# A change to a kernel

A Trainium2 kernel in raw Bass. Each change is traced through the code before it is run; then its result is given, and at the end why.

## The inputs

From the reference program:

~~~python
D_MODEL = 1024
BATCH = 1
SEQ = 128
DEPTH = 4
DEC_BATCH = 1
DEC_SEQ = 128
PAST_LEN = 128
GRID_W = 64
N_MIXERS = 3
N_A = (DEPTH + 2) // 3
N_B = (DEPTH + 1) // 3
N_C = DEPTH // 3
NORM_EPS = 1e-6
D_FF = 256 * ((8 * D_MODEL // 3 + 255) // 256)
FFN_CONV = 3
ML_D_IN = 2 * D_MODEL
ML_HEADS = 4
ML_DK = ML_D_IN // (2 * ML_HEADS)
ML_DV = ML_D_IN // ML_HEADS
ML_CONV = 3
ML_CHUNK = 128
HEAD_DIM = 64
SWA_HEADS = D_MODEL // HEAD_DIM
SWA_KV = SWA_HEADS // 4
SWA_WINDOW = 128
Q_BLOCK = 128
ROPE_BASE = 10000.0
NA_HEADS = D_MODEL // HEAD_DIM
NA_KH = 8
NA_KW = 16
NEG_INF = -1e30
kernel_name = 'hybrid_mlstm_swa_natten_diffusion_step'
~~~

The reference program's inputs, by name, type and shape:

~~~text
x_prompt: float32 [1, 128, 1024]
x_sample: float32 [1, 128, 1024]
state_mlstm_C: float32 [1, 2, 2, 4, 256, 512]
state_mlstm_n: float32 [1, 2, 2, 4, 256]
state_mlstm_m: float32 [1, 2, 2, 4]
cache_swa_k: float32 [1, 1, 4, 128, 64]
cache_swa_v: float32 [1, 1, 4, 128, 64]
cache_na_k: float32 [1, 1, 16, 128, 64]
cache_na_v: float32 [1, 1, 16, 128, 64]
c: float32 [1, 1024]
c_ctx: float32 [1024]
ada_w: float32 [4, 1024, 6144]
ada_b: float32 [4, 6144]
norm_w: float32 [4, 2, 1024]
final_norm_w: float32 [1024]
ffn_w_up: float32 [4, 1024, 5632]
ffn_conv_w: float32 [4, 3, 5632]
ffn_conv_b: float32 [4, 5632]
ffn_w_down: float32 [4, 2816, 1024]
ml_w_up: float32 [2, 1024, 4096]
ml_conv_w: float32 [2, 3, 2048]
ml_conv_b: float32 [2, 2048]
ml_w_qk: float32 [2, 2048, 2048]
ml_w_v: float32 [2, 2048, 2048]
ml_w_gate: float32 [2, 2048, 16]
ml_b_gate: float32 [2, 16]
ml_norm_w: float32 [2, 2048]
ml_skip: float32 [2, 2048]
ml_w_down: float32 [2, 2048, 1024]
swa_w_qkv: float32 [1, 1024, 1536]
swa_sink: float32 [1, 16]
swa_w_o: float32 [1, 1024, 1024]
na_w_qkv: float32 [1, 1024, 3072]
na_rpb: float32 [1, 16, 15, 31]
na_w_o: float32 [1, 1024, 1024]
~~~

## The kernel

This version passes the check below. Parts that the changes do not touch are left out, as marked.

~~~python
import math
import numpy as np
import concourse.bass as bass
import concourse.mybir as mybir
F32 = mybir.dt.float32
F32R = mybir.dt.float32r
ALU = mybir.AluOpType
ACT = mybir.ActivationFunctionType
AX_X = mybir.AxisListType.X
P = 128
D = 1024
DEPTH = 4
T = 128
NS = 2
TOK = NS * T
KD = D // P
# ... lines 17 to 19 left out
DIN = 2 * D
KI = DIN // P
MH = 4
DK = DIN // (2 * MH)
DV = DIN // MH
HD = 64
NH = D // HD
KV = NH // 4
# ... lines 28 to 32 left out
SPL = 4
MIXER = ["mlstm", "swa", "na", "mlstm"]
ML_INDEX = {0: 0, 3: 1}
ADA_TILES = 24
# ... lines 37 to 48 stand in the diff
    COL[_name] = _at
    _at += _n
NSMALL = _at
NORM_FILL = {0: (0, 0, 2), **{q: (1, 1, 3) for q in range(1, 2 * DEPTH - 1)}, 1: (0, 1, 4)}
# ... lines 53 to 124 left out
POS = {tile: n for n, tile in enumerate(ORDER)}
ADAS = [tile for tile in ORDER if tile[0] == "ada"]
MAIN = [tile for tile in ORDER if tile[0] != "ada"]
INDEX = {tile: n for tiles in (MAIN, ADAS) for n, tile in enumerate(tiles)}
def mod_index(i, phase):
    return 3 * i + phase - ((i, phase) > (COLUMN_LAYER, 1))
def chunked(w, k0, nk, c0, nc):
    return w[k0 * P:(k0 + nk) * P, c0:c0 + nc].reshape(nk, P, nc).transpose(1, 0, 2).reshape(P, nk * nc)
def unit(u, nk):
    if nk == KD and u < 4 * nk:
# ... lines 135 to 141 left out
def units(w, t):
# ... lines 143 to 147 left out
    return np.concatenate(out, 1)
def host_tile(tile, w):
    kind, i = tile[0], tile[1]
    j = ML_INDEX.get(i, 0)
    if kind == "ada":
        p, k = divmod(tile[2], ADA_PHASE)
        rows = w["ada_w"][i][k * P:(k + 1) * P]
        return np.concatenate([rows[:, v * D:(v + 1) * D] for v in MOD_SOURCE[2 * p:2 * p + 2]], 1)
    if kind == "ml_x":
        return chunked(w["ml_w_up"][j], 0, 8, 256 * tile[2], 256)
    if kind == "ml_z":
        return chunked(w["ml_w_up"][j], 0, 8, DIN + 256 * tile[2], 256)
    if kind == "ml_qk":
        return chunked(w["ml_w_qk"][j], 8 * tile[3], 8, 256 * tile[2], 256)
    if kind == "ml_v":
        return chunked(w["ml_w_v"][j], 2 * tile[3], 2, 1024 * tile[2], 1024)
# ... lines 164 to 168 left out
    if kind == "q":
        return chunked(w["swa_w_qkv"][0], 4 * tile[3], 4, 512 * tile[2], 512)
    if kind == "kv":
        return chunked(w["swa_w_qkv"][0], 4 * tile[2], 4, 1024, 512)
    if kind == "qkv":
        return chunked(w["na_w_qkv"][0], 4 * tile[4], 4, 1024 * tile[2] + 512 * tile[3], 512)
    if kind == "o":
        return units(w["swa_w_o" if MIXER[i] == "swa" else "na_w_o"][0], tile[2])
    if kind == "ffn_up":
        return chunked(w["ffn_w_up"][i], 0, 8, 256 * tile[2], 256)
    return units(w["ffn_w_down"][i], tile[2])
HEAD_ORDER = [4 * g + p // 2 + 2 * (p % 2) for g in range(NH // 4) for p in range(4)]
def columns(v):
    return np.asarray(v).reshape(-1, P).T
def host_arrays(w):
    f = np.float32
    stream = np.empty((NT, P, TILE), f)
    for n, tile in enumerate(ORDER):
        stream[n] = host_tile(tile, w)
    small = np.zeros((P, NSMALL), f)
    def put(name, a, rows=P):
        a = np.asarray(a, f)
        small[:rows, COL[name]:COL[name] + a.shape[1]] = a
    r = np.arange(P)
    put("ident", np.eye(P))
    put("mask_f", np.where(r[:, None] <= r[None, :], 0.0, NEG))
    put("mask_b", np.where(r[:, None] >= r[None, :], 0.0, NEG))
    col = r % 64
    start = np.clip(col - 8, 0, 64 - 16)
    ok = (col[None, :] >= start[:, None]) & (col[None, :] < start[:, None] + 16)
    put("na_mask", np.where(ok, 0.0, NEG))
    put("ones", np.ones((P, 1)))
    inv = np.power(f(10000.0), -np.arange(16, dtype=f) / f(16))
    ang = np.stack([(r // 64).astype(f)[:, None] * inv, col.astype(f)[:, None] * inv], 1)
    cos, sin = np.cos(ang), np.sin(ang)
    put("cos", np.stack([cos, cos], 2).reshape(P, 64))
    put("sin", np.stack([-sin, sin], 2).reshape(P, 64))
# ... lines 206 to 209 left out
    put("ml_conv_b", columns(w["ml_conv_b"]))
    put("ml_norm_w", columns(w["ml_norm_w"]))
    put("ml_skip", columns(w["ml_skip"]))
    put("n0", columns(w["state_mlstm_n"][0]))
# ... lines 214 to 220 stand in the diff
    put("ada_c", np.concatenate([columns(w["ada_b"][COLUMN_LAYER].reshape(6, D)[v]) for v in MOD_SOURCE[2:4]], 1))
    ada_b = np.zeros((DEPTH, 4, 32, 3, ADA_N), f)
    ada_b[:, :, 0:NS] = w["ada_b"].reshape(DEPTH, 6, D)[:, MOD_SOURCE].reshape(DEPTH, 3, 4, 1, ADA_N).transpose(0, 2, 3, 1, 4)
    dq = np.arange(T)
    dr = (dq // 64)[None, :] - (dq // 64)[:, None] + 7
    dc = np.clip((dq % 64)[None, :] - (dq % 64)[:, None], -15, 15) + 15
    rpb = w["na_rpb"][0][HEAD_ORDER][:, dr, dc]
    return {
        "stream": stream, "small": small,
        "ada_cols": np.stack([np.ascontiguousarray(w["ada_w"][COLUMN_LAYER][:, v * D + g * P:v * D + (g + 1) * P].T)
                              for g in range(KD) for v in MOD_SOURCE[2:4]]),
        "cond_rows": np.concatenate([w["c_ctx"].reshape(-1), w["c"][0].reshape(-1)]).reshape(16, P).astype(f),
# ... lines 233 to 239 stand in the diff
        "na_cache": np.concatenate([w["cache_na_k"][0, 0].transpose(1, 0, 2).reshape(T, D),
                                    w["cache_na_v"][0, 0].transpose(1, 0, 2).reshape(T, D)], 1),
    }
OUTPUTS = [("y_prompt", (1, T, D)), ("y_sample", (1, T, D)), ("new_C", (1, 2, 2, MH, DK, DV)),
           ("new_n", (1, 2, 2, MH, DK)), ("new_m", (1, 2, 2, MH)),
           ("swa_k", (1, 1, KV, T, HD)), ("swa_v", (1, 1, KV, T, HD)),
           ("na_k", (1, 1, NH, T, HD)), ("na_v", (1, 1, NH, T, HD))]
def build(nc, io):
    base = (nc.sbuf_base + 63) // 64 * 64
    KB = 1024
    def sb(name, cols, dt, at, rows=P):
        return nc.alloc_sbuf_tensor_at(name, [rows, cols], dt, offset=base + at)
    raw = [sb(f"raw{r}", TILE, F32, 8 * KB * r) for r in range(RAW)]
    spl_hi = [sb(f"spl_hi{r}", HALF, F32R, 32 * KB + 4 * KB * r) for r in range(SPL)]
    spl_lo = [sb(f"spl_lo{r}", HALF, F32R, 48 * KB + 4 * KB * r) for r in range(SPL)]
    x = sb("x", KD * TOK, F32, 64 * KB)
    H = sb("H", 2 * KD * TOK, F32R, 72 * KB)
# ... lines 257 to 262 stand in the diff
    B_both = B[:, :].rearrange("p (e k t) -> p k e t", e=2, t=TOK)
    XCS = sb("XCS", KI * TOK, F32, rX)
    v = sb("v", NS * DIN, F32, rB)
    ST = sb("ST", MH * TOK, F32, rB + 16 * KB)
# ... lines 267 to 269 left out
    stage_a = [rT + 8 * KB, rB + 24 * KB]
    E, Pw, Em, den = ([sb(f"{name}{b}", 2 * TOK, F32, stage_a[b] + 2 * KB * o) for b in range(2)]
                      for o, name in enumerate(("E", "Pw", "Em", "den")))
    qs_hi = sb("qs_hi", 4 * T, F32R, rT + 8 * KB)
    qs_lo = sb("qs_lo", 4 * T, F32R, rT + 10 * KB)
    kw = [sb(f"kw{b}", 2 * DK, F32, rT + 12 * KB + 2 * KB * b) for b in range(2)]
    kw += [kw[0], sb("kw3", 2 * DK, F32, rB + 16 * KB)]
    hn = sb("hn", NS * DV, F32, rW + 4 * KB)
    xa = sb("xa", KD * TOK, F32, rT)
# ... lines 279 to 287 stand in the diff
    ow = [sb(f"ow{b}", 2 * TOK, F32, rW + 4 * KB + 2 * KB * b) for b in range(2)]
    cond_all = sb("cond_all", NS * D, F32, rB + 12 * KB)
    product = sb("product", D, F32, rB + 20 * KB)
    column = [sb(f"column{b}", D, F32, rB + 24 * KB + 4 * KB * b) for b in range(2)]
# ... lines 292 to 296 left out
    tg, tv, sg, gt = ([sb(f"{name}{b}", 2 * TOK, F32, rX + 4 * KB * o + 2 * KB * b) for b in range(2)]
                      for o, name in enumerate(("tg", "tv", "sg", "gt")))
    up = [sb(f"up{b}", 2 * TOK, F32, rW + 2 * KB * b) for b in range(3)]
    G = sb("G", 4 * NJ * TOK, F32R, rA)
    qrow = sb("qrow", NS * D, F32, rA)
    krow = sb("krow", NS * D, F32, rA + 8 * KB)
    vrow = sb("vrow", NS * D, F32, rA + 16 * KB)
    rope_t = sb("rope_t", 512, F32, rA + 28 * KB)
    rope_u = sb("rope_u", 512, F32, rA + 30 * KB)
    qT = sb("qT", KD * TOK, F32, rB)
    kT = sb("kT", KD * 3 * T, F32, rB + 8 * KB)
    cache = sb("cache", 2 * D, F32, rB + 20 * KB)
    Ea = [sb("Ea0", 4 * T, F32, rA + 24 * KB), sb("Ea1", 4 * TOK, F32, rB + 28 * KB)]
    Sa = sb("Sa", 4 * TOK, F32, rX)
    PTa = [sb("PTa0", 4 * T, F32, rT + 8 * KB), sb("PTa1", 4 * TOK, F32, rX + 4 * KB)]
    O_hi = sb("O_hi", KD * TOK, F32R, rW)
    O_lo = sb("O_lo", KD * TOK, F32R, rA)
    bias = sb("bias", NH * T, F32, rX + 8 * KB)
    yrow = sb("yrow", NS * D, F32, rA + 8 * KB)
    at = 192 * KB
    def small_sb(name, cols, dt=F32, rows=P):
        nonlocal at
        t = sb(name, cols, dt, at, rows)
        at += (cols * 4 + 63) // 64 * 64
        return t
    small = small_sb("small", NSMALL)
    ada_b = small_sb("ada_b", 3 * ADA_N)
    mod_b = small_sb("mod_b", ADA_N)
    coef_a = small_sb("coef_a", KD * NS)
    coef_b = small_sb("coef_b", KD * NS)
    coef_g = [small_sb(f"coef_g{v}", KD * NS) for v in range(2)]
    cond = small_sb("cond", KD * NS)
    cond_wide = small_sb("cond_wide", KD * ADA_M)
    rstd = small_sb("rstd", NS)
    half_pow = small_sb("half_pow", NS)
    var = small_sb("var", NS)
    bn = small_sb("bn", NS * 6)
    mv = small_sb("mv", NS * 2)
    ccol = small_sb("ccol", NS * 36)
# ... lines 336 to 342 stand in the diff
    last_e = small_sb("last_e", 2 * MH)
    nsink = small_sb("nsink", NH)
    mx = small_sb("mx", 4)
    nm = small_sb("nm", 4)
    sums = small_sb("sums", 4)
    esink = small_sb("esink", 4)
    rsum = small_sb("rsum", 4)
    credit = small_sb("credit", 8)
# ... lines 351 to 353 left out
    ACC, UP, ADA_PS, MISC = ps[0:4], ps[4:6], ps[6], ps[7]
    SCORES = (UP[1], MISC)
    UPS = (two[2], two[0], two[1])
    ROWS = (UP[0], UP[1], ADA_PS, ACC[0])
    def sc(name, k=0, n=1, rows=P, r0=0):
        return small[r0:r0 + rows, COL[name] + k:COL[name] + k + n]
    ident = small[:, COL["ident"]:COL["ident"] + P]
# ... lines 361 to 364 left out
    def beside(t, g, e):
        return t[:, g * 1024:(g + 1) * 1024].rearrange("p (k e t) -> p k e t", e=2, t=TOK)[:, :, e]
    names = """raw0 raw1 raw2 raw3 hi_done lo_done half_used
        loads x_loaded cond_silu cond_zero cond_done ada_used dot_done column0 column1 condr_landed condr_silu condr_kept conda_landed misc_init
# ... lines 369 to 375 stand in the diff
        z_silu z_mul z_hi z_lo
        up_hi up_sum tg_done cg_half cg_done tv_done cv_half cv_done sg_done gt_done ghi_done glo_done
        cache_landed bias_landed row_a row_d row_k row_v roped tq_mm tq_a tq_d tk_mm tk_a tk_d kv_landed
        s_mm nm_done exp_done esink_in esink_done rsum_done pn_done pt_mm pt_a pt_d o_mm o_hi o_lo
        xa_done yt_mm yrow_a yrow_d y_landed""".split()
    S = {n: nc.alloc_semaphore(n) for n in names}
# ... lines 382 to 396 left out
    def split_lo(dve, n, halves=(0, 1)):
# ... lines 398 to 400 left out
        for h in halves:
            m = 2 * n + h
            dve.wait_ge(S["hi_done"], m + 1)
            dve.tensor_tensor(spl_lo[m % SPL][:, :], raw[r % RAW][:, h * HALF:(h + 1) * HALF],
                              spl_hi[m % SPL][:, :].bitcast(F32), ALU.subtract).then_inc(S["lo_done"], 1)
# ... lines 406 to 430 left out
    with nc.Block() as block:
# ... lines 432 to 461 left out
        def _(pe):
            def weights_stationary(n, chunk, k0, bank, first, last, norm=None):
                for h in range(2):
                    m = 2 * n + h
                    pe.wait_ge(S["lo_done"], m + 1)
                    for k in range(4):
                        if norm is not None and k % 2 == 0:
                            pe.wait_ge(S["h_done"], 4 * norm + 2 * h + k // 2 + 1)
                        for b in range(2):
                            c = slice(k * 256 + b * P, k * 256 + b * P + P)
                            w_hi, w_lo = spl_hi[m % SPL][:, c], spl_lo[m % SPL][:, c]
# ... lines 473 to 480 left out
            def queries_keys(n, k0, banks):
                for h in range(2):
                    m = 2 * n + h
                    pe.wait_ge(S["lo_done"], m + 1)
                    for k in range(4):
                        kk = k0 + 4 * h + k
                        blocks = [slice(k * 256 + b * P, k * 256 + b * P + P) for b in range(2)]
                        for b, c in enumerate(blocks):
                            pe.matmul(v3(banks[b][:, :], TOK), spl_hi[m % SPL][:, c], B_both[:, kk], start=kk == 0, stop=False,
                                      skip_group_check=True)
# ... lines 491 to 494 left out
            def wide_up(n, banks, norm=None):
                for h in range(2):
                    m = 2 * n + h
                    pe.wait_ge(S["lo_done"], m + 1)
                    for k in range(4):
# ... lines 500 to 506 left out
                        for b, c in enumerate(blocks):
                            mm = pe.matmul(banks[:, b * 512:b * 512 + TOK], spl_lo[m % SPL][:, c],
                                           H[:, kk * 512:kk * 512 + TOK], start=False, stop=kk == KD - 1,
                                           skip_group_check=True)
                    mm.then_inc(S["half_used"], 1)
            def rows_stationary(n, chunk, first, last, free=None):
                for h in range(2):
                    m = 2 * n + h
                    pe.wait_ge(S["lo_done"], m + 1)
                    for s in range(NS):
                        if first and h == 0:
                            free(s)
                        a_hi, a_lo = chunk(h, s)
# ... lines 520 to 527 left out
            def half_rows(tile, banks, h_base=None):
                t = tile[-1]
                for h in range(2):
# ... lines 531 to 534 left out
                    for k in range(2):
                        for s in range(NS):
                            a_hi, a_lo = both_of(H)(4 * t + 2 * h + k, s)
# ... lines 538 to 542 left out
            def project_wide(n0, t, nk, r, rows, chunk, ready):
                for h in range(2):
# ... lines 545 to 547 left out
                    for c in range(0, 8, 2):
# ... lines 549 to 552 left out
                        if pair < 3:
# ... lines 554 to 557 left out
                            for o, b in enumerate(blocks):
                                mm = pe.matmul(ps[2 * pair + o][:, 0:TOK], spl_lo[m % SPL][:, b], x_hi, start=False, stop=en,
                                               skip_group_check=True)
# ... lines 561 to 563 left out
                        for o, b in enumerate(blocks):
                            out = ACC[0][:, o * TOK:(o + 1) * TOK]
                            w_hi, w_lo = spl_hi[m % SPL][:, b], spl_lo[m % SPL][:, b]
                            pe.matmul(out, w_hi, x_hi, start=st and o == 0, stop=False, skip_group_check=True)
                            pe.matmul(out, w_hi, x_lo, start=False, stop=False, skip_group_check=True)
                            mm = pe.matmul(out, w_lo, x_hi, start=False, stop=en and o == 1, skip_group_check=True)
                    mm.then_inc(S["half_used"], 1)
            def project(n0, t, nk, chunk, ready=None, halves=(0, 1)):
                for h in halves:
# ... lines 573 to 576 left out
                    for c in range(8):
                        pair, k, o = unit(16 * t + 8 * h + c, nk)
                        w_hi, w_lo = (w[m % SPL][:, c * P:(c + 1) * P] for w in (spl_hi, spl_lo))
# ... lines 580 to 582 left out
                        pe.matmul(out, w_hi, x_hi, start=st, stop=False, skip_group_check=True)
                        pe.matmul(out, w_hi, x_lo, start=False, stop=False, skip_group_check=True)
                        mm = pe.matmul(out, w_lo, x_hi, start=False, stop=en, skip_group_check=True)
                    mm.then_inc(S["half_used"], 1)
            def ada(i, g):
# ... lines 588 to 592 left out
                for j in range(4):
                    mm = pe.matmul(ADA_PS[32 * j:32 * j + ADA_M, 0:ADA_N], cond_wide[:, k * ADA_M:(k + 1) * ADA_M],
                                   raw[r % RAW][:, j * ADA_N:(j + 1) * ADA_N], start=k == 0, stop=k == ADA_PHASE - 1,
                                   skip_group_check=True)
# ... lines 597 to 610 left out
            def both(hi, lo):
                return lambda k, s=None: (col(hi, k, s), col(lo, k, s))
            def both_of(t):
                return lambda k, s=None: (col(t, 2 * k, s), col(t, 2 * k + 1, s))
            def square_sums(q):
                pe.wait_ge(S["sqa_done"], 3 * (q + 1))
                for s in range(NS):
                    pe.matmul(MISC[:, s:s + 1], sqa[:, s * T:(s + 1) * T], sc("ones"), start=s == 0, stop=False,
                              skip_group_check=True)
                for c in range(2):
                    pe.wait_ge(S["sq_done"], 5 * q + 4 + c)
                    for s in range(NS):
                        mm = pe.matmul(MISC[:, s:s + 1], sq[1][:, c * TOK + s * T:c * TOK + (s + 1) * T], sc("ones"),
                                       start=False, stop=c == 1, skip_group_check=True)
                mm.then_inc(S["ssq_mm"], 1)
            def roots(q):
                pe.wait_ge(S["rstd_done"], q + 1)
                for s in range(NS):
                    mm = pe.matmul(MISC[:, TOK + s * T:TOK + (s + 1) * T], rstd[:, s:s + 1].to_broadcast([P, P]), ident,
                                   start=s == 0, stop=s == 1, skip_group_check=True)
# ... lines 631 to 649 left out
            def mlstm(i):
                j = ML_INDEX[i]
                n0 = INDEX["ml_x", i, 0]
                for t in range(8):
                    pe.wait_ge(S["conv_done"], 8 * j + t + 1)
# ... lines 655 to 668 stand in the diff
                for t in range(16):
# ... lines 670 to 675 stand in the diff
                        if hs in (0, 6):
                            pe.wait_ge(S["qk_sum"], 16 * j + (14, 16)[hs // 6])
                        for c in range(2):
                            mm = pe.matmul(ACC[b][:, (hs % 4) * T:(hs % 4 + 1) * T], col(K, 2 * h + c, s),
                                           col(Q, 2 * h + c, s), start=hs % 4 == 0 and c == 0, stop=c == 1,
                                           skip_group_check=True)
# ... lines 682 to 686 left out
                pe.wait_ge(S["row_dve"], ROW_DVE * j + ROW_C)
                for s in range(NS):
                    mm = pe.transpose(MISC[:, 36 * s:36 * s + 36], gc[0:36, s * T:(s + 1) * T], ident[0:36, 0:36])
                mm.then_inc(S["c_mm"], 1)
                n0 = INDEX["ml_v", i, 0, 0]
                for half in range(2):
# ... lines 693 to 699 left out
                    for t in range(8):
                        h, step = divmod(8 * half + t, 4)
                        rows_stationary(n0 + 8 * half + t, lambda k, s: both(A_hi, A_lo)(2 * t + k, s),
# ... lines 703 to 729 left out
                for t in range(8):
                    project_wide(n0, t, KI, 2 * i, lambda k: A_both[:, k], both(A_hi, A_lo), ready)
            def denominators(j, h):
# ... lines 733 to 737 left out
                pe.matmul(UP[0][:, :], sc("ones").to_broadcast([P, P]), Pw[h % 2][:, :], start=True, stop=False,
                          skip_group_check=True)
                for d in range(2):
                    for c in range(2):
                        o = 16 * j + (4 * d + h) * 2 + c
                        mm = pe.matmul(UP[0][:, (2 * d + 1) * T:(2 * d + 2) * T],
                                       sc("n0", o).to_broadcast([P, P]), state_queries(h, d)[:, c, :],
                                       start=False, stop=d == 1 and c == 1, skip_group_check=True)
                mm.then_inc(S["den_mm"], 1)
            def values(i, j, h):
# ... lines 748 to 751 left out
                pe.matmul(ACC[1][:, :], PT[:, h * TOK + T:(h + 1) * TOK], v[:, DIN + h * DV:DIN + (h + 1) * DV],
                          start=True, stop=False, skip_group_check=True)
                pe.wait_ge(S["qs_lo_done"], q + 1)
                for d in range(2):
                    m = 2 * n + d
                    pe.wait_ge(S["lo_done"], m + 1)
                    for c in range(2):
                        o = slice((2 * c + d) * T, (2 * c + d + 1) * T)
                        for a, w in ((qs_hi, spl_hi), (qs_hi, spl_lo), (qs_lo, spl_hi)):
                            mm = pe.matmul(ACC[1][:, :], a[:, o], w[m % SPL][:, c * DV:(c + 1) * DV], start=False,
                                           stop=d == 1 and c == 1 and a is qs_lo, skip_group_check=True)
                    mm.then_inc(S["half_used"], 1)
            def state(j, h, parts=range(4)):
# ... lines 765 to 768 left out
                for part in parts:
                    d, c = divmod(part, 2)
# ... lines 771 to 789 left out
            def attention(i):
                a = i - 1
                nb = 4 if a == 0 else 8
                A, B = (ACC[0], ACC[1]), (UP[1], MISC)
# ... lines 794 to 816 left out
                def scores(u):
# ... lines 818 to 822 left out
                    for p in range(4):
                        hd = HEAD_ORDER[4 * g + p]
                        r0 = HD * (hd % 2)
# ... lines 826 to 1052 left out
        def _(act):
            def copy(out, in_, sem, scale=1.0):
                act.activation(out, in_, ACT.Copy, scale=scale).then_inc(S[sem], 1)
# ... lines 1056 to 1071 left out
            def norm(q):
# ... lines 1073 to 1077 left out
                for g in range(4):
                    act.wait_ge(S["hf_done"], 4 * q + g + 1)
                    copy(beside(H, g, 0), v3(hf[g % 2][:, :], TOK), "hhi_done")
# ... lines 1081 to 1091 left out
            def part(t, base_):
                return t[:, base_ * 512:(base_ + 1) * 512]
            def mlstm(i):
                j = ML_INDEX[i]
                act.dma_start(wg_raw[:, :], io["w_gate"][j]).then_inc(S["wg_landed"], 16)
                n0 = INDEX["ml_x", i, 0]
                def silu_hi(t):
# ... lines 1099 to 1103 left out
                    copy(part(B_hi, t), ow[t % 2][:, :], "xc_hi")
                for t in range(8):
                    split_hi(act, n0 + t + 1)
                    tile_used(act, n0 + t)
                    copy(part(A_hi, t), UP[t % 2][:, :], "xm_hi")
                    for b in range(2):
                        w = COL["ml_conv_w"] + (3 * j + 1) * KI + 2 * t + b
                        c = COL["ml_conv_b"] + j * KI + 2 * t + b
                        act.activation(t1[t % 2][:, b * TOK:(b + 1) * TOK], UP[t % 2][:, b * TOK:(b + 1) * TOK],
                                       ACT.Identity, bias=small[:, c:c + 1],
# ... lines 1114 to 1135 stand in the diff
                        act.wait_ge(S["row_act"], ROW_ACT * j + 1)
                        act.activation(gA[0:36, :], gA[0:36, :], ACT.Ln, bias=1.0).then_inc(S["row_act"], 1)
                    if g == 3:
                        act.wait_ge(S["row_dve"], ROW_DVE * j + ROW_G)
# ... lines 1140 to 1145 stand in the diff
                             scale=DK ** -0.5)
                n0 += 8
                for g in range(4):
                    split_hi(act, n0 + 2 * g + 1)
                    split_hi(act, n0 + 2 * g + 2)
                    tile_used(act, n0 + 2 * g + 1)
                    for b in range(2):
                        copy(K[:, g * 512 + b * TOK:g * 512 + (b + 1) * TOK], ACC[g % 2 * 2 + b][:, 0:TOK], "qk_evac")
                    if g == 0:
                        act.wait_ge(S["row_dve"], ROW_DVE * j + ROW_RB)
                        act.wait_ge(S["row_act"], ROW_ACT * (j + 1))
# ... lines 1157 to 1165 left out
                for half in range(2):
# ... lines 1167 to 1176 left out
                    for c in range(2):
                        copy(v[:, half * 1024 + c * 512:half * 1024 + (c + 1) * 512], ACC[c][:, :], "v_evac_a")
# ... lines 1179 to 1182 left out
                def z_hi(t):
                    act.wait_ge(S["z_mul"], 2 + 8 * j + t + 1)
                    copy(part(A_hi, t), part(XCS, t), "z_hi")
                def queries(h):
                    if h:
                        tile_used(act, INDEX["ml_C", i, h - 1])
                    copy(qs_hi[:, :], Q[:, 2 * h * TOK:(2 * h + 2) * TOK], "qs_hi_done")
# ... lines 1190 to 1223 left out
                project(INDEX["ml_down", i, 0], 8, KI, 2 * i + 1)
# ... lines 1225 to 1234 left out
            def exps(j, h):
                q = 4 * j + h
                act.wait_ge(S["arg_done"], 2 * q + 2)
                for d in range(2):
                    for s in range(NS):
                        o = (2 * d + s) * T
                        act.activation(E[h % 2][:, o:o + T], E[h % 2][:, o:o + T], ACT.Exp,
                                       bias=ccol[:, 36 * s + 32 * d + h:36 * s + 32 * d + h + 1]
# ... lines 1243 to 1277 left out
            def attention(i):
# ... lines 1279 to 1356 left out
                else:
                    act.dma_start(bias[:, :], io["rpb"]).then_inc(S["bias_landed"], 16)
# ... lines 1359 to 1413 left out
            def ffn(i):
# ... lines 1415 to 1417 left out
                def taps(dst, u, blk, sem):
                    act.wait_ge(S["up_sum"], 2 * NJ * i + u + 1)
                    for b in range(2):
                        o, k = slice(b * TOK, (b + 1) * TOK), blk + u // 2 * 2 + b
                        act.activation(dst[:, o], up[u % 3][:, o], ACT.Identity, bias=small[:, b0 + k:b0 + k + 1],
                                       scale=small[:, w0 + k:w0 + k + 1]).then_inc(S[sem], 1)
# ... lines 1424 to 1455 left out
            act.dma_start(small[:, :], io["small"]).then_inc(S["loads"], 16)
# ... lines 1457 to 1459 left out
            act.activation(cond[:, :], sc("cond", 0, 2 * KD), ACT.Silu).then_inc(S["cond_silu"], 1)
# ... lines 1461 to 1470 left out
            for k, name in enumerate(("z_silu",)):
                act.activation(credit[0:1, 4 + k:5 + k], sc("ones", rows=1), ACT.Copy).then_inc(S[name], 2)
# ... lines 1473 to 1497 left out
        def _(dve):
# ... lines 1499 to 1552 left out
            def inverse_rms(q):
                link.wait()
                dve.wait_ge(S["ssq_mm"], q + 1)
                dve.tensor_scalar(var[:, :], MISC[:, 0:NS], 1.0, D * EPS, ALU.mult, ALU.add).then_inc(S["xvar_done"], 1)
                dve.wait_ge(S["rbc_mm"], q + 1)
            def normal(out, src, g):
                return dve.tensor_tensor(v3(out, TOK), v3(src[:, g * 512:(g + 1) * 512], TOK),
                                         MISC[:, TOK:2 * TOK].unsqueeze(1).to_broadcast([P, 2, TOK]), ALU.mult)
            def norm(q):
                if q:
                    inverse_rms(q)
                def h_lo(g):
                    dve.wait_ge(S["hhi_done"], 4 * q + g + 1)
                    dve.tensor_tensor(beside(H, g, 1), v3(hf[g % 2][:, :], TOK), beside(H, g, 0).bitcast(F32),
                                      ALU.subtract).then_inc(S["h_done"], 1)
# ... lines 1568 to 1581 left out
            def dot(i, u):
# ... lines 1583 to 1585 left out
                for s in range(NS):
                    o, done = (n * KD + g) * NS + s, 2 * u + s
# ... lines 1588 to 1606 left out
            def side_taps(dst, bank, blk, before, after, half_sem, half_base, done_sem):
# ... lines 1608 to 1611 left out
                for b, (d, p) in enumerate(views):
                    dve.scalar_tensor_tensor(d[:, :, 1:T], p[:, :, 0:T - 1], small[:, before + blk + b:before + blk + b + 1],
                                             d[:, :, 1:T], ALU.mult, ALU.add).then_inc(S[half_sem], 1)
                dve.wait_ge(S[half_sem], half_base)
                for b, (d, p) in enumerate(views):
                    ins = dve.scalar_tensor_tensor(d[:, :, 0:T - 1], p[:, :, 1:T],
                                                   small[:, after + blk + b:after + blk + b + 1],
                                                   d[:, :, 0:T - 1], ALU.mult, ALU.add)
                ins.then_inc(S[done_sem], 1)
            def part(t, base_):
                return t[:, base_ * 512:(base_ + 1) * 512]
            def mlstm(i):
                j = ML_INDEX[i]
                n0 = INDEX["ml_x", i, 0]
                w0 = COL["ml_conv_w"] + 3 * j * KI
                def xc_lo(t):
                    dve.wait_ge(S["xc_hi"], 8 * j + t + 1)
                    dve.tensor_tensor(part(B_lo, t), ow[t % 2][:, :], part(B_hi, t).bitcast(F32),
                                      ALU.subtract).then_inc(S["xc_lo"], 1)
                for t in range(8):
# ... lines 1632 to 1634 left out
                    dve.wait_ge(S["t1_done"], 2 * k + 2)
                    dve.tensor_tensor(part(A_lo, t), UP[t % 2][:, :], part(A_hi, t).bitcast(F32),
                                      ALU.subtract).then_inc(S["xm_lo"], 1)
                    side_taps(t1[t % 2], UP[t % 2], 2 * t, w0, w0 + 2 * KI, "conv_half",
# ... lines 1639 to 1648 stand in the diff
                        o = slice(g * 512 + b * TOK, g * 512 + (b + 1) * TOK)
                        dve.wait_ge(S["qk_evac"], 16 * j + 2 * done + b + 1)
                        dve.scalar_tensor_tensor(dst[:, o], ACC[g % 2 * 2 + b][:, TOK:2 * TOK], scale, dst[:, o], ALU.mult,
                                                 ALU.add).then_inc(S["qk_sum"], 1)
                n0 = INDEX["ml_qk", i, 0, 0]
                for g in range(4):
                    split_lo(dve, n0 + 2 * g + 1)
                    if g == 2 and i:
                        dve.wait_ge(S["dot_done"], 32)
                        for n, coef in enumerate(coef_g):
# ... lines 1659 to 1665 stand in the diff
                        dve.wait_ge(S["row_act"], ROW_ACT * j + 2)
                        row.wait()
                        row(dve.tensor_tensor(gM[0:36, :], gM[0:36, :], gA[0:36, :], ALU.subtract))
                        row.wait()
                        def scan(dst, src, add, op, initial):
                            for r0, step in ((0, 1), (32, -1)):
                                for s in range(NS):
                                    o = slice(s * T, (s + 1) * T)
                                    rows = slice(r0, r0 + MH)
                                    other = gz[rows, 0:T] if add else src[rows, o][:, ::step]
                                    init = initial(r0, s)
# ... lines 1677 to 1679 left out
                        scan(gb, gM, True, ALU.add, lambda r0, s: 0.0)
                        row(dve.tensor_tensor(gc[0:36, :], gI[0:36, :], gb[0:36, :], ALU.subtract))
                        row.wait()
                        scan(gG, gc, False, ALU.max,
                             lambda r0, s: sc("m0", j, rows=MH, r0=r0) if s else 0.0)
                        dve.wait_ge(S["xcs_done"], 2 + 8 * (j + 1))
                        row(dve.tensor_scalar(RB[0:36, 0:TOK], gG[0:36, :], -1.0, None, ALU.mult))
                        row(dve.scalar_tensor_tensor(RB[0:36, TOK:2 * TOK], gb[0:36, :], -1.0, gG[0:36, :],
                                                     ALU.mult, ALU.subtract))
# ... lines 1689 to 1691 left out
                        for r0, last in ((0, TOK + T - 1), (32, TOK)):
                            dve.tensor_scalar(m_out[r0:r0 + MH, :], RB[r0:r0 + MH, last:last + 1], -1.0, None,
# ... lines 1694 to 1703 left out
                dve.wait_ge(S["c_mm"], j + 1)
                row(dve.tensor_copy(ccol[:, :], MISC[:, 0:72]))
                assert row.n == ROW_DVE * (j + 1)
# ... lines 1707 to 1723 left out
                def z_mul(t):
                    dve.wait_ge(S["hc_done"], 4 * j + t // 2 + 1)
                    dve.wait_ge(S["z_silu"], 2 + 8 * j + t + 1)
                    dve.tensor_tensor(part(XCS, t), part(XCS, t), t1[t % 2][:, :], ALU.mult).then_inc(S["z_mul"], 1)
                def z_lo(t):
                    dve.wait_ge(S["z_hi"], 8 * j + t + 1)
                    dve.tensor_tensor(part(A_lo, t), part(XCS, t), part(A_hi, t).bitcast(F32),
                                      ALU.subtract).then_inc(S["z_lo"], 1)
# ... lines 1732 to 1801 left out
            def queries(j, h):
                q = 4 * j + h
                dve.wait_ge(S["qs_hi_done"], q + 1)
                dve.tensor_tensor(qs_lo[:, :], Q[:, 2 * h * TOK:(2 * h + 2) * TOK], qs_hi[:, :].bitcast(F32),
                                  ALU.subtract).then_inc(S["qs_lo_done"], 1)
            def head(i, j, h):
# ... lines 1808 to 1818 left out
                for s in range(NS):
                    dve.tensor_scalar(hn[:, s * DV:(s + 1) * DV], ACC[s][:, :], mv[:, 2 * s:2 * s + 1],
                                      rstd[:, s:s + 1], ALU.subtract, ALU.mult).then_inc(S["hn_done"], 1)
# ... lines 1822 to 1845 left out
            def attention(i):
# ... lines 1847 to 1859 left out
                def maxima(u):
# ... lines 1861 to 1878 left out
                    if a == 0:
# ... lines 1880 to 1882 left out
                        dve.tensor_tensor(esink[:, :], nm[:, :], nsink[:, 4 * g:4 * g + 4],
                                          ALU.subtract).then_inc(S["esink_in"], 1)
# ... lines 1885 to 1900 left out
                def attended(u):
                    g, s = u // 2, u % 2
                    dve.wait_ge(S["o_hi"], 8 * a + u + 1)
                    dve.tensor_tensor(out_pairs(O_lo, g, s), v3(UP[0][:, 0:TOK], T), out_pairs(O_hi, g, s).bitcast(F32),
                                      ALU.subtract).then_inc(S["o_lo"], 1)
# ... lines 1906 to 1914 left out
                    link(dve.tensor_scalar(nsink[:, :], sc("sink", 0, NH), -1.0, None, ALU.mult))
# ... lines 1916 to 2024 left out
            def ffn(i):
                n0 = INDEX["ffn_up", i, 0]
                w0 = COL["ffn_conv_w"] + 3 * i * FB
                def gated_lo(j):
                    dve.wait_ge(S["ghi_done"], NJ * i + j + 1)
                    dve.tensor_tensor(beside(G, j, 1), v3(gt[j % 2][:, :], TOK), beside(G, j, 0).bitcast(F32),
                                      ALU.subtract).then_inc(S["glo_done"], 1)
# ... lines 2032 to 2061 left out
                    link(dve.tensor_copy(v3(coef_a[:, :], NS), sc("final_w", 0, KD).unsqueeze(2)
                                         .to_broadcast([P, KD, NS])))
# ... lines 2064 to 2086 left out
            dve.tensor_scalar(var[:, :], MISC[:, 0:NS], 1.0, D * EPS, ALU.mult, ALU.add).then_inc(S["xvar_done"], 1)
# ... lines 2088 to 2166 left out
ROW_ABS, ROW_C, ROW_G, ROW_RB, ROW_DVE = 1, 8, 13, 14, 15
# ... lines 2168 to 2183 left out
~~~

## The check

Each version is built for the chip and then run in the instruction-level simulator with its race detector on. The run must end, and the outputs must be finite and agree with the reference within bounds. A version can fail by a data race, a semaphore race, a deadlock, NaN or inf, wrong values, a read of memory that it has not written, or a refusal by the build. The simulator fills memory that was never written with NaN and refuses most reads of bytes that still belong to an earlier tile.

## Change 1, to the kernel above

~~~diff
--- before.py
+++ after.py
@@ -37,12 +37,13 @@
 ADA_PHASE = 8
 ADA_M = 32
 ADA_N = 512
+GATE_M = 32
 SHIFT1, SCALE1, GATE1, GATE2, SHIFT2, SCALE2 = range(6)
 MOD_SOURCE = [0, 1, 2, 5, 3, 4]
 _SMALL = [("ident", 128), ("mask_f", 128), ("mask_b", 128), ("na_mask", 128), ("ones", 1), ("cos", 64),
           ("sin", 64), ("ffn_conv_w", DEPTH * 3 * FB), ("ffn_conv_b", DEPTH * FB), ("norm_w", DEPTH * 2 * KD),
           ("ml_conv_w", 2 * 3 * KI), ("ml_conv_b", 2 * KI), ("ml_norm_w", 2 * KI), ("ml_skip", 2 * KI),
-          ("n0", 2 * 16), ("m0", 2), ("b_gate", 2), ("sink", NH), ("final_w", KD), ("cond", 2 * KD), ("ada_c", 2 * KD)]
+          ("n0", 2 * 16), ("m0", 2), ("b_gate", 4), ("gate_sum", 72), ("sink", NH), ("final_w", KD), ("cond", 2 * KD), ("ada_c", 2 * KD)]
 COL = {}
 _at = 0
 for _name, _n in _SMALL:
@@ -214,7 +215,11 @@
     for j in range(2):
         small[0:MH, COL["m0"] + j] = w["state_mlstm_m"][0, j, 0]
         small[32:32 + MH, COL["m0"] + j] = w["state_mlstm_m"][0, j, 1]
-        small[0:16, COL["b_gate"] + j] = w["ml_b_gate"][j]
+        for k, r0 in enumerate((0, 0, 32, 32)):
+            small[r0:r0 + MH, COL["b_gate"] + 2 * j + k % 2] = w["ml_b_gate"][j][MH * k:MH * (k + 1)]
+    for k, r0 in enumerate((0, 0, 32, 32)):
+        for h in range(MH):
+            small[MH * k + h::32, COL["gate_sum"] + 36 * (k % 2) + r0 + h] = 1.0
     put("final_w", columns(w["final_norm_w"]))
     put("sink", np.broadcast_to(w["swa_sink"][0][HEAD_ORDER], (P, NH)))
     put("cond", np.stack([columns(w["c_ctx"]), columns(w["c"][0])], 2).reshape(P, 2 * KD))
@@ -233,7 +238,8 @@
         "x": np.concatenate([w["x_prompt"][0], w["x_sample"][0]], 0).T.reshape(KD, P, TOK).transpose(1, 0, 2)
              .reshape(P, KD * TOK),
         "ada_b": ada_b.reshape(DEPTH, P, 3 * ADA_N),
-        "w_gate": np.stack([chunked(w["ml_w_gate"][j], 0, KI, 0, 16) for j in range(2)]),
+        "w_gate": np.stack([chunked(np.pad(w["ml_w_gate"][j], ((0, 0), (0, GATE_M - 16))), 0, KI, 0, GATE_M)
+                            for j in range(2)]),
         "rpb": np.ascontiguousarray(rpb.transpose(1, 0, 2)).reshape(T, NH * T),
         "swa_cache": np.concatenate([np.repeat(w[n][0, 0].transpose(1, 0, 2), 2, axis=1).reshape(T, 2 * KV * HD)
                                      for n in ("cache_swa_k", "cache_swa_v")], 1),
@@ -257,6 +263,7 @@
     rA, rB, rX, rT, rW = 88 * KB, 120 * KB, 152 * KB, 168 * KB, 184 * KB
     A = sb("A", 2 * KI * TOK, F32R, rA)
     A_hi, A_lo = A[:, 0:KI * TOK], A[:, KI * TOK:2 * KI * TOK]
+    A_plain = sb("A_plain", 2 * KI * TOK, F32, rA)
     A_both = A[:, :].rearrange("p (e k t) -> p k e t", e=2, t=TOK)
     B = sb("B", 2 * KI * TOK, F32R, rB)
     B_hi, B_lo = B[:, 0:KI * TOK], B[:, KI * TOK:2 * KI * TOK]
@@ -279,9 +286,7 @@
     hf = [sb(f"hf{b}", 2 * TOK, F32, rT + 8 * KB + 2 * KB * b) for b in range(2)]
     sqa = sb("sqa", 2 * TOK, F32, rT + 8 * KB)
     sq = [sb(f"sq{b}", 2 * TOK, F32, rT + 12 * KB + 2 * KB * b) for b in range(2)]
-    wg_raw = sb("wg_raw", KI * 16, F32, rT)
-    wg_hi = sb("wg_hi", KI * 16, F32R, rT + 1 * KB)
-    wg_lo = sb("wg_lo", KI * 16, F32R, rT + 2 * KB)
+    wg_raw = sb("wg_raw", KI * GATE_M, F32, rT)
     Q = sb("Q", KD * TOK, F32, rT)
     K = sb("K", KD * TOK, F32, rT + 8 * KB)
     t1 = [sb(f"t1_{b}", 2 * TOK, F32, rW + 2 * KB * b) for b in range(2)]
@@ -336,7 +341,7 @@
     dots = small_sb("dots", 2 * KD * NS)
     cond_row = small_sb("cond_row", P, rows=16)
     gI, gF, gA, gM, gb, gc, gG = (small_sb(n, TOK) for n in ("gI", "gF", "gA", "gM", "gb", "gc", "gG"))
-    g16 = small_sb("g16", TOK)
+    g_parts = small_sb("g_parts", TOK)
     gz = small_sb("gz", T)
     m_out = small_sb("m_out", 1)
     n_out = small_sb("n_out", 2 * DK)
@@ -369,7 +374,7 @@
         adab_landed modb_done modT_mm modT_done
         sq_done sqa_done ssq_mm xvar_done pool_chain rstd_done rbc_mm hm_done hf_done hhi_done h_done x_done x_half dve_link
         xm_hi xm_lo t1_done conv_half conv_done xc_done xc_hi xc_lo xcs_done
-        wg_landed wg_hi_done wg_done gates_mm g16_done rows_landed row_dve row_act c_mm
+        wg_landed gates_mm parts_done gate_rows_mm gate_rows row_dve row_act c_mm
         qk_evac qk_sum st_mm st_evac v_evac_a v_evac_d
         rows_kept bc_even bc_odd arg_done e_done em_done qs_done p_done den_mm den_done qs2_done qs_hi_done qs_lo_done pt_done var_done
         root_done hn_done ht_mm hc_done kw_done cn_mm cn_evac n_mm n_evac c_landed n_landed m_done m_landed
@@ -655,14 +660,16 @@
                     weights_stationary(n0 + t, both_of(H), 0, UP[t % 2], True, True,
                                        2 * i if t == 0 else None)
                 fill(CONV_FILL[i])
-                pe.wait_ge(S["wg_done"], j + 1)
+                pe.wait_ge(S["wg_landed"], 16 * (j + 1))
                 pe.wait_ge(S["xm_lo"], 8 * (j + 1))
-                for k in range(KI):
-                    w_hi, w_lo = wg_hi[:, 16 * k:16 * k + 16], wg_lo[:, 16 * k:16 * k + 16]
-                    a_hi, a_lo = both(A_hi, A_lo)(k)
-                    pe.matmul(MISC[0:16, 0:TOK], w_hi, a_hi, start=k == 0, stop=False)
-                    pe.matmul(MISC[0:16, 0:TOK], w_hi, a_lo, start=False, stop=False)
-                    mm = pe.matmul(MISC[0:16, 0:TOK], w_lo, a_hi, start=False, stop=k == KI - 1)
+                for k0 in range(0, KI, 4):
+                    for part in range(2):
+                        for b in range(4):
+                            o = (part * KI + k0 + b) * TOK
+                            mm = pe.matmul(MISC[32 * b:32 * b + GATE_M, 0:TOK],
+                                           wg_raw[:, GATE_M * (k0 + b):GATE_M * (k0 + b + 1)], A_plain[:, o:o + TOK],
+                                           start=k0 == part == 0, stop=k0 + 4 == KI and part == 1,
+                                           skip_group_check=True)
                 mm.then_inc(S["gates_mm"], 1)
                 pe.wait_ge(S["xc_lo"], 2 + 8 * (j + 1))
                 n0 = INDEX["ml_qk", i, 0, 0]
@@ -670,6 +677,12 @@
                     if t % 2 == 0 and 4 * j + t // 2 >= 2:
                         pe.wait_ge(S["qk_sum"], 2 * (8 * j + t // 2) - 2)
                     queries_keys(n0 + t, 8 * (t % 2), ACC[t // 2 % 2 * 2:t // 2 % 2 * 2 + 2])
+                    if t == 0:
+                        pe.wait_ge(S["parts_done"], j + 1)
+                        for g in range(2):
+                            mm = pe.matmul(MISC[0:36, g * TOK:(g + 1) * TOK], sc("gate_sum", 36 * g, 36), g_parts[:, :],
+                                           start=g == 0, stop=g == 1, skip_group_check=True)
+                        mm.then_inc(S["gate_rows_mm"], 1)
                 for b in range(2):
                     for hs in range(4 * b, 4 * b + 4):
                         h, s = hs // 2, hs % 2
@@ -1114,22 +1127,13 @@
                                        scale=small[:, w:w + 1]).then_inc(S["t1_done"], 1)
                     if t:
                         silu_hi(t - 1)
-                    if t == 1:
-                        act.wait_ge(S["wg_landed"], 16 * (j + 1))
-                        copy(wg_hi[:, :], wg_raw[:, :], "wg_hi_done")
                 silu_hi(7)
                 n0 = INDEX["ml_qk", i, 0, 0]
                 for g in range(4):
                     split_hi(act, n0 + 2 * g + 1)
                     if g == 0:
                         act.wait_ge(S["gates_mm"], j + 1)
-                        act.activation(g16[0:16, :], MISC[0:16, 0:TOK], ACT.Identity,
-                                       bias=sc("b_gate", j, rows=16)).then_inc(S["g16_done"], 1)
-                        act.wait_ge(S["g16_done"], j + 1)
-                        if j:
-                            act.wait_ge(S["row_dve"], ROW_DVE * j)
-                        for k, (t, r) in enumerate([(gI, 0), (gF, 0), (gI, 32), (gF, 32)]):
-                            act.dma_start(t[r:r + 4, :], g16[4 * k:4 * k + 4, :]).then_inc(S["rows_landed"], 16)
+                        copy(g_parts[:, :], MISC[:, 0:TOK], "parts_done")
                     if g == 1:
                         act.wait_ge(S["row_dve"], ROW_DVE * j + ROW_ABS)
                         act.activation(gA[0:36, :], gA[0:36, :], ACT.Exp, scale=-1.0).then_inc(S["row_act"], 1)
@@ -1140,6 +1144,13 @@
                         act.activation(RBW[0:36, :], RB[0:36, T:TOK], ACT.Exp,
                                        bias=sc("m0", j, rows=36)).then_inc(S["row_act"], 1)
                     split_hi(act, n0 + 2 * g + 2)
+                    if g == 0:
+                        act.wait_ge(S["gate_rows_mm"], j + 1)
+                        if j:
+                            act.wait_ge(S["row_dve"], ROW_DVE * j)
+                        for k, t in enumerate((gI, gF)):
+                            act.activation(t[0:36, :], MISC[0:36, k * TOK:(k + 1) * TOK], ACT.Identity,
+                                           bias=sc("b_gate", 2 * j + k, rows=36)).then_inc(S["gate_rows"], 1)
                     tile_used(act, n0 + 2 * g + 1)
                     for b in range(2):
                         copy(Q[:, g * 512 + b * TOK:g * 512 + (b + 1) * TOK], ACC[g % 2 * 2 + b][:, 0:TOK], "qk_evac",
@@ -1639,10 +1650,6 @@
                               2 * k + 2, "conv_done")
                     if t:
                         xc_lo(t - 1)
-                    if t == 1:
-                        dve.wait_ge(S["wg_hi_done"], j + 1)
-                        dve.tensor_tensor(wg_lo[:, :], wg_raw[:, :], wg_hi[:, :].bitcast(F32),
-                                          ALU.subtract).then_inc(S["wg_done"], 1)
                 xc_lo(7)
                 def with_low(dst, g, done, scale):
                     for b in range(2):
@@ -1659,7 +1666,7 @@
                             link(dve.tensor_tensor(v3(coef[:, :], NS), v3(dots[:, n * KD * NS:(n + 1) * KD * NS], NS),
                                                    sc("ada_c", n * KD, KD).unsqueeze(2).to_broadcast([P, KD, NS]), ALU.add))
                     if g == 1:
-                        dve.wait_ge(S["rows_landed"], 64 * (j + 1))
+                        dve.wait_ge(S["gate_rows"], 2 * (j + 1))
                         row(dve.scalar_tensor_tensor(gA[0:36, :], gF[0:36, :], -1.0, gF[0:36, :], ALU.mult, ALU.max))
                         row(dve.tensor_scalar(gM[0:36, :], gF[0:36, :], 0.0, None, ALU.min))
                     if g == 2:
~~~

### Trace

1. The diff in order.
- Constants: `GATE_M = 32`; `b_gate` goes from 2 to 4 columns and `gate_sum` adds 72, so `small` grows by 74 columns.
- Host: `b_gate` is laid out on rows 0-3 and 32-35, and `gate_sum` gets its ones.
- `w_gate` is padded to 32 columns per chunk.
- `A_plain` is an F32 name over A. `wg_raw` becomes 512 columns at rT; `wg_hi` and `wg_lo` go. `g16` becomes `g_parts`, same size.
- Semaphores: four names leave; `parts_done`, `gate_rows_mm`, `gate_rows` enter.
- PE: gate matmuls into four quadrants of `MISC`, then two summing matmuls after t == 0.
- ACT: one copy to `g_parts`, two biased activations to `gI`, `gF`; the row DMAs and the `wg_hi` copy go.
- DVE: the `wg_lo` block goes; the g == 1 wait moves to `gate_rows`.

2. Do the host tables place the gates as before? Formerly rows 4k..4k+3 of `g16` went to (gI,0), (gF,0), (gI,32), (gF,32). Now k=0 sets rows h, 32+h, 64+h, 96+h of column h. k=1 sets rows 4+h (+32b) of column 36+h; k=2 rows 8+h of column 32+h; k=3 rows 12+h of column 36+32+h. Slice 36g therefore yields gI for g=0 and gF for g=1, on rows 0-3 and 32-35. The bias columns 2j (k even) and 2j+1 (k odd) agree. Columns 4..31 of the table are zero, giving zeros in those rows.

3. Gate matmul indices: k0 = 0, 4, 8, 12, part 0..1, b 0..3. First trip: weights 0:32, `A_plain` 0:256, output `MISC[0:32, 0:256]`. Middle, k0=8, part 1, b=2: weights 320:352, A offset (16+10)*256 = 6656, which is chunk 10 of A_lo. Last: weights 480:512, offset 31*256 = 7936, end 8192 = 2*KI*TOK. Every chunk meets its own weights in hi and lo, so the four partial sums add to W·xm. The old code dropped only lo·lo; the new product is fp32, no less precise.

4. Accumulation flags: `start=k0 == part == 0` is true only for k0=0, part=0, once per b. By the Trainium skill on PSUM, a start clears the bank in the quadrants written. Each b owns one quadrant (32b to 32b+31), so no start clears another's sum. Padding to 32 means all 128 rows of `g_parts` are real values or zeros, not NaN against a zero weight.

5. Summing matmuls: output `MISC[0:36, 0:256]` with start, then `MISC[0:36, 256:512]` without. The first clears quadrants 0 and 1 of the whole bank; columns 256:512 then have clear bits and are overwritten. The old norm broadcast in those columns does not leak in. Both operands are F32, K=128, M=36, N=256: legal.

6. Who writes the bytes of `A_plain`? A_hi is written by ACT (`xm_hi`) and A_lo by DVE after it waits on `t1_done`, which ACT raises after the A_hi copy. PE waits `xm_lo >= 8*(j+1)`, covering all sixteen chunks in both halves. The alias has the same offset and length, and F32 reads the stored bits unchanged. That closes it.

7. `wg_raw` spans rT to rT+2 KiB. PE waits `wg_landed >= 16*(j+1)`. ACT issues the j=1 DMA only after it waited `gates_mm` for j=0, so the count cannot mix. Q at g=0 overwrites rT..rT+2 KiB, but ACT waits `gates_mm` before that, and PE has read all weights. At i=3 does the wider DMA hit a live reader? Among printed names only `xa` and `Q` lie in that extra KiB; `hf`, `sqa`, `sq`, `PTa0` start at rT+8 KiB or above. Q's j=0 uses end long before; `xa` uses are in left-out lines, its `xa_done` name standing next to the final output's.

8. Removed waits: PE lost `wg_done` from DVE. The kept `xm_lo >= 8*(j+1)` is a later DVE event than the t == 1 subtraction, so any DVE initialisation reaching ACT through `gates_mm` remains ordered. The activations now write rows 4..31 of `gI` and `gF` also; a prior initialising write stands in unseen lines, but one covering rows 0 and 32 had to be ordered against the old DMAs at the same ACT point.

9. Handshake on `MISC`: PE `gates_mm` → ACT copy → `parts_done` → PE sums → `gate_rows_mm` → ACT reads → `gate_rows` 2(j+1) → DVE. The next printed write to `MISC` is the transpose after `ROW_C`, which DVE reaches only past `gate_rows`. For j=1, ACT waits `row_dve >= 15` before rewriting `gI`. `g_parts` is rewritten only after `gate_rows_mm` of j=0.

10. Can the round trip deadlock? ACT at g=0 does `split_hi(n0+1)`, whose four split slots need the tile before n0 released, which PE does before the gates. Then it copies parts. `split_hi(n0+2)` needs tile n0's halves, used by PE at t=0 before its `parts_done` wait. PE then sums without needing tile n0+1, and ACT's `gate_rows_mm` wait ends. `tile_used(n0+1)` waits for PE t=1, which PE reaches after. With j=1 the same order holds. No cycle.

11. Space: `small` goes from 1693 to 1767 columns if FB is 44, that is 6784 to 7104 bytes, +320. Printed small allocations then come to 29248 bytes above 192 KiB, ending at 225856 plus `base`; 224 KiB is 229376. That leaves 3520 bytes minus `base`. The Trainium skill puts usable space nearer 208 KiB with the descriptor scratch, yet the previous version ended at 225536, so that reserve is not applied here. `base` and lines 351-353 are not printed, so the total cannot be completed. No printed line shows an overflow.

12. Operand legality: ACT reads `MISC` and writes fp32 SBUF from partition 0; the bias is [36,1] on the same rows. Column tiles at 0, 32, 64, 96 match the output starts. The final increment rides on the last matmul, and the skill page on TensorE gives completion in program order.

13. Weighed: indices, flags, handshakes and slot order all close. The riskiest new access is the summing write into `MISC[0:36, 0:512]` over the bank ACT reads, closed by `pe.wait_ge(S["parts_done"], j + 1)`. The residual doubt is the 320-byte growth near the top of SBUF. The forecast is a pass.

Verdict before the run: it passes the check (chance of passing: 85 in 100).

### Result

The version read memory that it had not written, or went out of bounds.

~~~text
RuntimeError: Attempt to read data for sbuf tensor A_plain_64 (id: 21) accessed memory that's potentially conflicting with
  - A_63 (line 257, 
~~~

## Trying a fix

The message names a read through `A_plain_64` that meets bytes of `A_63`, allocated at line 257; the rest of that entry is cut. Both tensors start at `rA` and hold 2*KI*TOK = 8192 four-byte columns. ACT writes `part(A_hi, t)` and DVE writes `part(A_lo, t)`, both views of `A`; no printed line writes `A_plain`. The gate matmul then reads `A_plain[:, o:o + TOK]`. Waiting for `xm_lo` orders the writes but does not make them writes of the second tensor, so step 6 was wrong to accept the alias. The added allocation and its use set the fault off. The repair has to read the writer's own tensor as F32. `.bitcast(F32)` on `A_hi` or `A_lo` does so, as DVE already does with `part(A_hi, t)`. No other newly added printed alias repeats the slip.

~~~diff
--- before.py
+++ after.py
@@ -264,5 +264,4 @@
     A = sb("A", 2 * KI * TOK, F32R, rA)
     A_hi, A_lo = A[:, 0:KI * TOK], A[:, KI * TOK:2 * KI * TOK]
-    A_plain = sb("A_plain", 2 * KI * TOK, F32, rA)
     A_both = A[:, :].rearrange("p (e k t) -> p k e t", e=2, t=TOK)
     B = sb("B", 2 * KI * TOK, F32R, rB)
@@ -666,7 +665,8 @@
                     for part in range(2):
                         for b in range(4):
-                            o = (part * KI + k0 + b) * TOK
+                            o = (k0 + b) * TOK
                             mm = pe.matmul(MISC[32 * b:32 * b + GATE_M, 0:TOK],
-                                           wg_raw[:, GATE_M * (k0 + b):GATE_M * (k0 + b + 1)], A_plain[:, o:o + TOK],
+                                           wg_raw[:, GATE_M * (k0 + b):GATE_M * (k0 + b + 1)],
+                                           (A_hi, A_lo)[part][:, o:o + TOK].bitcast(F32),
                                            start=k0 == part == 0, stop=k0 + 4 == KI and part == 1,
                                            skip_group_check=True)
~~~

The moving operand now belongs to tensor `A`, whose sixteen chunks in each half are covered by the `xm_lo` wait. Offsets run from 0 to 15*256 within `A_hi` or `A_lo`, the same bytes as before, and both matmul operands are F32. The patch adds no space or count. The first fault may have hidden another in the wider `wg_raw` transfer over `xa` or in the `MISC` exchange; the printed waits make that unlikely. Chance of passing: 88 in 100.

The patched version passed the check.

The run confirms that reading the gate operand through `A_hi` and `A_lo` removes the refusal and that no second fault lay behind it in this check; the patched version was not run on a chip. PE reads the same bytes as F32 after the same `xm_lo` wait, so the program does what it did before and only the check is quiet. The patch gives up no overlap and no part of the change. The run did not test the hunks separately.

## Why change 1 failed

The deciding rule comes from the check's text and the message: most reads of bytes that still belong to another tensor are refused, this gate matmul's among them, even when element width, offset and write order are right. Before the change, the gate matmuls took their moving operands from `both(A_hi, A_lo)(k)`, views of the tensor that ACT and DVE had written.

The code settles the chip side: both forms read the same bytes as F32. Only the checker objects.

The trace in hindsight. Step 6 found the writers and the order, then closed with "The alias has the same offset and length, and F32 reads the stored bits unchanged." That settles the values, not ownership, so the step's last words, "That closes it.", are false for this check. The printed code showed the problem: `A_plain` has one allocation, one read and no write, while DVE lines read F32R tensors as F32 through `part(A_hi, t).bitcast(F32)`. The patched version uses that form.

Step 11 counts the growth correctly at 320 bytes, and space was not the fault. Step 13 named the summing write as the riskiest access and missed the new name altogether.

To carry over. When a change adds a second allocation over live bytes to read them, in the same dtype or another, look for the last write to those bytes; where it was made under the old name, this checker refuses most such reads, a plain matmul operand's among them, while a `bitcast` of the written tensor passes.
